# A change to a kernel

A Trainium2 kernel in raw Bass. Each change is traced through the code before it is run; then its result is given, and at the end why.

## The inputs

From the reference program:

~~~python
D_MODEL = 1024
BATCH = 1
SEQ = 512
DEPTH = 1
RWKV_HEAD = 64
RWKV_WIDTH = D_MODEL
RWKV_HEADS = RWKV_WIDTH // RWKV_HEAD
DECAY_LORA = 64
ICLR_LORA = 64
VALUE_LORA = 32
GATE_LORA = 128
RWKV_GN_EPS = 64e-5
MAMBA_EXPAND = 2
MAMBA_INNER = MAMBA_EXPAND * D_MODEL
MAMBA_HEAD = 64
MAMBA_HEADS = MAMBA_INNER // MAMBA_HEAD
MAMBA_GROUPS = 4
MAMBA_STATE = 128
MAMBA_CONV = 4
SSD_CHUNK = 128
MAMBA_XBC = MAMBA_INNER + 2 * MAMBA_GROUPS * MAMBA_STATE
RWKV_COLS = 3 * RWKV_WIDTH + DECAY_LORA + ICLR_LORA + GATE_LORA
MAMBA_COLS = MAMBA_INNER + MAMBA_XBC + MAMBA_HEADS
GATE_COLS = 2 * D_MODEL
IN_COLS = RWKV_COLS + MAMBA_COLS + GATE_COLS
N_EXPERT_GROUPS = 4
EXPERTS_PER_GROUP = 8
N_EXPERTS = N_EXPERT_GROUPS * EXPERTS_PER_GROUP
TOP_K_INNER = 2
EXPERT_FF = D_MODEL // 2
EXPERT_BLOCK = 256
NORM_EPS = 1e-6
kernel_name = 'hybrid_rwkv7_mamba2_hmoe_block'
~~~

The reference program's inputs, by name, type and shape:

~~~text
x: float32 [1, 512, 1024]
norm1_g: float32 [1, 1024]
w_in: float32 [1, 1024, 10528]
mu_rwkv: float32 [1, 3328]
w0: float32 [1, 1024]
w_decay2: float32 [1, 64, 1024]
a0: float32 [1, 1024]
w_iclr2: float32 [1, 64, 1024]
w_gate2: float32 [1, 128, 1024]
k_k: float32 [1, 1024]
k_a: float32 [1, 1024]
r_k: float32 [1, 16, 64]
lnx_g: float32 [1, 1024]
lnx_b: float32 [1, 1024]
w_rwkv_o: float32 [1, 1024, 1024]
w_v1: float32 [0, 1024, 32]
mu_v: float32 [0, 32]
v0: float32 [0, 1024]
w_v2: float32 [0, 32, 1024]
conv_w: float32 [1, 4, 3072]
conv_b: float32 [1, 3072]
dt_bias: float32 [1, 32]
a_log: float32 [1, 32]
d_skip: float32 [1, 32]
mnorm_g: float32 [1, 2048]
w_mamba_o: float32 [1, 2048, 1024]
w_out: float32 [1, 1024, 1024]
norm2_g: float32 [1, 1024]
w_rg: float32 [1, 1024, 4]
b_rg: float32 [1, 4]
w_re: float32 [1, 1024, 32]
b_re: float32 [1, 32]
w_e1: float32 [1, 32, 1024, 512]
w_e3: float32 [1, 32, 1024, 512]
w_e2: float32 [1, 32, 512, 1024]
final_g: float32 [1024]
~~~

## The kernel

This version passes the check below. Parts that the changes do not touch are left out, as marked.

~~~python
import concourse.bass as bass
from concourse import mybir
from contextlib import ExitStack
F32 = mybir.dt.float32
I32 = mybir.dt.int32
ALU = mybir.AluOpType
ACT = mybir.ActivationFunctionType
AX = mybir.AxisListType
P = 128
D_MODEL = 1024
SEQ = 512
TILES = SEQ // P
KT = D_MODEL // P
RWKV_HEAD = 64
PAIRS = D_MODEL // P
# ... lines 16 to 18 left out
GROUPS = 4
HEADS_PER_GROUP = 8
MAMBA_HEADS = GROUPS * HEADS_PER_GROUP
# ... lines 22 to 26 left out
C_COL = B_COL + GROUPS * P
DT_COL = C_COL + GROUPS * P
GATE_COL = DT_COL + MAMBA_HEADS
N_GROUPS = 4
N_EXPERTS = 32
# ... lines 32 to 38 stand in the diff
LEVELS = 6
def hybrid_block_kernel(nc, a, out):
    ctx = ExitStack()
    with ctx:
        def sem(name):
            return ctx.enter_context(nc.semaphore(name))
        def sb(name, cols):
            return ctx.enter_context(nc.sbuf_tensor(name, [P, cols], F32))
        hT_t = sb("hT", KT * SEQ)
# ... lines 48 to 52 left out
        hT = hT_t[:, :].rearrange("p (k t) -> p k t", k=KT)
# ... lines 54 to 64 left out
        ident, head_ones, ones = kc(P), kc(P), kc(P)
# ... lines 66 to 76 left out
        oprm = kc(8)
        dt_tok = kc(TILES * MAMBA_HEADS)
        acs_tok = kc(TILES * MAMBA_HEADS)
        s_small = kc(64)
# ... lines 81 to 85 left out
        bk = [b[:, :] for b in bank]
        acs_d = nc.dram_tensor("acs_d", [MAMBA_HEADS, SEQ], F32, kind="Internal").ap()
        xs_d = nc.dram_tensor("xs_d", [XS_ROWS, D_MODEL], F32, kind="Internal").ap()
# ... lines 89 to 100 left out
        idx_i = ctx.enter_context(nc.sbuf_tensor("idx_i", [P, 2 * (P + 1)], I32))
# ... lines 102 to 134 left out
        xbcT = kb2(6 * SEQ).rearrange("p (m t) -> p m t", m=6)
        b_tk = kb2(SEQ)
        xdt = kb2(TILES * 512).rearrange("p (j n) -> p j n", j=TILES)
        xe = [kb2(512) for _ in range(2)]
        m_sb = [kb2(1024).rearrange("p (h t) -> p h t", h=8) for _ in range(2)]
        c_sb = [kb2(1024).rearrange("p (h t) -> p h t", h=8) for _ in range(2)]
        acs_bc = kb2(8 * SEQ).rearrange("p (h t) -> p h t", h=8)
        e_bc = kb2(8 * SEQ).rearrange("p (h t) -> p h t", h=8)
        state = [kb2(512) for _ in range(2)]
        s_dec = kb2(512)
# ... lines 145 to 149 left out
        SLOT = 12288
        w1_sb = [arena[:, s_ * SLOT:s_ * SLOT + 4096].rearrange("p (k n) -> p k n", k=KT) for s_ in range(2)]
        w3_sb = [arena[:, s_ * SLOT + 4096:s_ * SLOT + 8192].rearrange("p (k n) -> p k n", k=KT) for s_ in range(2)]
        w2_sb = [arena[:, s_ * SLOT + 8192:s_ * SLOT + 12288].rearrange("p (k n) -> p k n", k=FT) for s_ in range(2)]
# ... lines 154 to 159 stand in the diff
        t_b = [mg(SEQ), mg(SEQ)]
        x1_tok = ygT_t[:, :].rearrange("p (t d) -> p t d", t=TILES)
# ... lines 162 to 169 left out
        k8 = taker(ring_t)
        lg = k8(TILES * 36).rearrange("p (t n) -> p t n", t=TILES)
        g_l = lg[:, :, 0:4]
        e_l = lg[:, :, 4:36]
        rt = [k8(TILES * 32).rearrange("p (t n) -> p t n", t=TILES) for _ in range(7)]
        gs = [k8(TILES * 4).rearrange("p (t n) -> p t n", t=TILES) for _ in range(3)]
        sm = [k8(TILES) for _ in range(12)]
# ... lines 177 to 188 stand in the diff
        xs_sb = [k7(D_MODEL)[0:BLOCK] for _ in range(2)]
        xgT = k7(KT * BLOCK).rearrange("p (k s) -> p k s", k=KT)
        silu_hi = k7(EXPERT_FF)[BLOCK:2 * BLOCK]
        hid = k7(EXPERT_FF)[0:BLOCK]
        hidT = k7(FT * BLOCK).rearrange("p (k s) -> p k s", k=FT)
        y_out = [k7(D_MODEL)[0:BLOCK] for _ in range(2)]
# ... lines 195 to 213 left out
        (pool_step, z_ready, taps_act, taps_done, xbc_ready, acs_bc_in, e_bc_ready, bt_tr) = (
            sem(n) for n in "pool_step z_ready taps_act taps_done xbc_ready acs_bc_in e_bc_ready bt_tr".split())
        (bt_tok_ready, xt_tr, xdt_ready, cprm_ready, d_ready, m_exp, m_ready, cb_mm) = (
            sem(n) for n in "bt_tok_ready xt_tr xdt_ready cprm_ready d_ready m_exp m_ready cb_mm".split())
        (c_ready, ym_mm, st_mm, te_in, te_ready, xe_ready, st_ready, yskip_ready) = (
            sem(n) for n in "c_ready ym_mm st_mm te_in te_ready xe_ready st_ready yskip_ready".split())
        (yg_ready, ysq_ready, gn_mm, gn_ready, act_group, dve_group, sig_ready, merged_ready) = (
# ... lines 221 to 228 stand in the diff
            sem(n) for n in "silu_ready hid_ready hid_tr hidT_ready y2_mm ycopy_a ycopy_b yst0".split())
        (yst1, yg_in0, yg_in1, experts_done, ysum, final_ready, out_stored) = (
            sem(n) for n in "yst1 yg_in0 yg_in1 experts_done ysum final_ready out_stored".split())
        w_loaded = [sem(f"w_loaded{i}") for i in range(5)]
        slot_done = [sem(f"slot_done{i}") for i in range(5)]
        def chain(eng, step, base):
            count = [0]
            def link(ins):
                ins.then_inc(step, 1)
                count[0] += 1
                eng.wait_ge(step, base + count[0])
# ... lines 240 to 244 left out
        BASE_PAIR = [1, 1, 0, 0, 0]
        BASE_GROUP = [BASE_PAIR[i] + (PAIRS if i < 3 else 0) for i in range(5)]
# ... lines 247 to 258 left out
        E_W1, E_W3, E_W2 = a["w_e1"][0], a["w_e3"][0], a["w_e2"][0]
        block = ctx.enter_context(nc.Block())
        @block.sync
        def _(sp):
            for t in range(TILES):
                sp.dma_start(x_tok[:, t, :], a["x"][0, t * P:(t + 1) * P, :]).then_inc(x_in, 16)
            def row(dst, src, n):
                sp.dma_start(dst[0:n, :], src.rearrange("(n m) -> n m", m=P)).then_inc(rows_in, 16)
# ... lines 267 to 296 left out
            sp.wait_ge(act_pair, PAIRS)
            sp.wait_ge(pe_pair, PAIRS)
# ... lines 299 to 330 stand in the diff
                sp.dma_start(x1_tok[:, t, :], a["x"][0, t * P:(t + 1) * P, :]).then_inc(x_in, 16)
            sp.dma_start(g2_bc, a["norm2_g"].broadcast_to([P, D_MODEL])).then_inc(router_in, 16)
            sp.dma_start(gf_bc, a["final_g"].unsqueeze(0).broadcast_to([P, D_MODEL])).then_inc(router_in, 16)
            sp.dma_start(wr_sb[:, :, 0:4], a["w_rg"][0].rearrange("(k p) m -> p k m", p=P)).then_inc(router_in, 16)
# ... lines 335 to 357 stand in the diff
            sp.wait_ge(out_stored, 16 * TILES)
        @block.gpsimd
        def _(pool):
            link = chain(pool, pool_step, 0)
            nc.gpsimd.memset(zero_tile, 0.0).then_inc(zeros_ready, 1)
            nc.gpsimd.iota(idx_i[:, 0:P], pattern=[[1, P]], base=0, channel_multiplier=0).then_inc(idx_ready, 1)
# ... lines 364 to 402 left out
            def group(g):
                for j in range(TILES):
                    if j > 0:
                        if j == 1:
                            pool.wait_ge(e_bc_ready, g + 1)
                            pool.wait_ge(xbc_ready, g * 6 + 6)
                        if j == 3:
                            pool.wait_ge(ym_mm, g * 4 + 2)
                        nc.gpsimd.tensor_tensor(
                            c_sb[j % 2], e_bc[:, :, j * P:(j + 1) * P],
                            xbcT[:, 5, j * P:(j + 1) * P].unsqueeze(1).broadcast_to([P, 8, P]), ALU.mult
                        ).then_inc(c_ready, 1)
                for j in range(TILES):
                    if j == 0:
                        pool.wait_ge(z_ready, g * 4 + 4)
                    pool.wait_ge(yskip_ready, g * 4 + j + 1)
                    nc.gpsimd.tensor_tensor(y_g[:, :, j * P:(j + 1) * P],
                                            y_m4[j % 2], zs[:, :, j * P:(j + 1) * P], ALU.mult
                                            ).then_inc(yg_ready, 1)
# ... lines 422 to 432 stand in the diff
                    nc.gpsimd.indirect_dma_start(
# ... lines 434 to 454 stand in the diff
                for k in range(2):
                    if t > 0:
                        pool.wait_ge(ysum, 2 * (t - 1) + k + 1)
                    nc.gpsimd.indirect_dma_start(
                        out=y_rows[k], out_offset=None, in_=xs_d,
                        in_offset=bass.IndirectOffsetOnAxis(ap=r_i[:, k * TILES + t:k * TILES + t + 1], axis=0)
# ... lines 461 to 464 left out
        def _(act):
# ... lines 466 to 543 left out
            with act.Fori(0, PAIRS) as c:
                pair(c)
                act.wait_ge(dve_pair, c + 1)
                act.wait_ge(bm_ready, c * 7 + 7)
# ... lines 548 to 555 stand in the diff
                                         bias=cprm[:, 5 * t + 4:5 * t + 5]).then_inc(taps_act, 1)
                    if t > 0:
                        act.wait_ge(taps_done, g * 6 + t)
# ... lines 559 to 564 stand in the diff
                        nc.scalar.activation(b_tk, bk[6], ACT.Copy).then_inc(bt_tok_ready, 1)
                    wait_group(act, 6 + m, g)
                    nc.scalar.activation(zs[:, m, :], bk[(6 + m) % 4], ACT.Silu).then_inc(z_ready, 1)
                for j in range(TILES):
                    act.wait_ge(te_in, g * 4 + j + 1)
                    nc.scalar.activation(te[j % 2], te[j % 2], ACT.Exp).then_inc(te_ready, 1)
                    act.wait_ge(d_ready, g * 4 + j + 1)
                    nc.scalar.activation(m_sb[j % 2], m_sb[j % 2], ACT.Exp).then_inc(m_exp, 1)
                act.wait_ge(yg_ready, g * 4 + 4)
                act.wait_ge(dve_done_e, g + 1)
                nc.scalar.activation(ysq2, y_g.rearrange("p m t -> p (m t)"), ACT.Square).then_inc(ysq_ready, 1)
                act.wait_ge(gn_ready, g + 1)
# ... lines 577 to 585 stand in the diff
                        act.wait_ge(merged_ready, jj * 2 + u - 1)
# ... lines 587 to 590 left out
            with act.Fori(1, KT // 2) as jj:
# ... lines 592 to 599 left out
            for t in range(TILES):
                for h in range(2):
                    act.wait_ge(norm_tr, 2 * TILES + 2 * t + h + 1)
                    nc.scalar.activation(h2T[:, 4 * h:4 * h + 4, t * P:(t + 1) * P],
                                         bk[h].rearrange("p (k t) -> p k t", k=4), ACT.Copy).then_inc(h2T_ready, 1)
            act.wait_ge(r_exp_in, 1)
# ... lines 606 to 631 stand in the diff
                act.wait_ge(ms_ready, t + 3)
                nc.scalar.activation(sm[1][:, t:t + 1], sm[1][:, t:t + 1], ACT.Sqrt).then_inc(rms_ready, 1)
        @block.vector
        def _(dve):
# ... lines 636 to 718 left out
            def pair(c):
# ... lines 720 to 766 left out
                for j in range(TILES):
# ... lines 768 to 777 left out
                    for h in range(2):
# ... lines 779 to 781 left out
                        if j == 0:
                            ins = V.tensor_scalar(dst, bk[5][q, q], f, None, ALU.mult)
                        else:
                            ins = V.scalar_tensor_tensor(dst, bk[5][q, q], f, fs[q, q], ALU.mult, ALU.add)
# ... lines 786 to 810 left out
            def group(g):
# ... lines 812 to 814 left out
                for t in range(6):
# ... lines 816 to 818 left out
                    for k in range(1, TAPS):
                        x = xbcT[:, t, k:SEQ]
                        ins = V.scalar_tensor_tensor(x, bk[t % 4][:, 0:SEQ - k], cprm[:, 5 * t + 3 - k:5 * t + 4 - k], x,
                                                     ALU.mult, ALU.add)
                        if k < TAPS - 1:
                            link(ins)
                        else:
                            ins.then_inc(taps_done, 1)
                for j in range(TILES):
                    dve.wait_ge(xt_tr, g * 4 + j + 1)
                    V.tensor_tensor(xdt[:, j, :].rearrange("p (h n) -> p h n", h=8), bk[4 + j % 2].rearrange("p (h n) -> p h n", h=8),
# ... lines 830 to 836 stand in the diff
                        dve.wait_ge(ym_mm, g * 4 + j - 1)
                    V.tensor_tensor(te[j % 2], acs_bc[:, :, j * P + P - 1], at, ALU.subtract).then_inc(te_in, 1)
                    link(V.tensor_tensor(m_sb[j % 2], acs_bc[:, :, tj], at.unsqueeze(2).broadcast_to([P, 8, P]), ALU.subtract))
                    V.tensor_tensor(m_sb[j % 2], m_sb[j % 2], neg_tri.unsqueeze(1).broadcast_to([P, 8, P]), ALU.add
                                    ).then_inc(d_ready, 1)
                    if j < TILES - 1:
                        dve.wait_ge(te_ready, g * 4 + j + 1)
                        dve.wait_ge(xdt_ready, g * 4 + j + 1)
                        if j == 2:
                            dve.wait_ge(st_mm, g * 3 + 1)
                        V.tensor_tensor(xe[j % 2].rearrange("p (h n) -> p h n", h=8), xdt[:, j, :].rearrange("p (h n) -> p h n", h=8),
                                        te[j % 2].unsqueeze(2).broadcast_to([P, 8, RWKV_HEAD]), ALU.mult).then_inc(xe_ready, 1)
                    dve.wait_ge(m_exp, g * 4 + j + 1)
# ... lines 850 to 867 stand in the diff
                    if j >= 2:
# ... lines 869 to 877 stand in the diff
                dve.wait_ge(act_group, g + 1)
                link(V.reciprocal(rstd2, rstd2))
                for m in range(4):
                    ins = V.scalar_tensor_tensor(ymT_t[:, bass.ds(g * 4 * SEQ + m * SEQ, SEQ)], y_g[:, m, :], oprm[:, m:m + 1], rstd2,
                                                 ALU.mult, ALU.mult)
                ins.then_inc(dve_group, 1)
                assert link.count[0] == GROUP_STEPS
# ... lines 885 to 893 stand in the diff
                    n = jj * 2 + u
# ... lines 895 to 915 left out
            lk(V.tensor_copy(pri, idx_i[:, 0:32]))
# ... lines 917 to 924 stand in the diff
            for t in range(TILES):
                lk(V.tensor_tensor(lg[:, t, :], bk[4][:, t * 36:(t + 1) * 36], br_bc, ALU.add))
            lk(V.tensor_reduce(sm[2], g_l, AX.X, ALU.max))
            lk(V.tensor_tensor(gs[0], g_l, bc(sm[2], 4), ALU.is_equal))
            V.tensor_tensor(gs[1], g_l, bc(sm[2], 4), ALU.subtract).then_inc(r_exp_in, 1)
# ... lines 930 to 936 left out
            for k in range(2):
# ... lines 938 to 943 left out
                if k == 0:
                    lk(V.tensor_scalar(rt[3], oh, -3.0 * BIG, None, ALU.mult))
                    lk(V.tensor_tensor(rt[0], rt[0], rt[3], ALU.add))
            V.tensor_tensor(rt[3], rt[1], rt[2], ALU.add).then_inc(sel_ready, 1)
            V.tensor_tensor(sm[5], sm[7], sm[6], ALU.subtract).then_inc(r_exp_in, 1)
# ... lines 949 to 970 stand in the diff
            lk(V.tensor_scalar(sm[9], sm[5], 1.0, None, ALU.add))
# ... lines 972 to 980 stand in the diff
                    w = i * 2 + u
                    dve.wait_ge(silu_ready, w + 1)
                    V.tensor_tensor(hid, silu_hi, bk[2 * u + 1][BLOCK:P, :], ALU.mult).then_inc(hid_ready, 1)
                    if not first:
                        dve.wait_ge(YST[u], i * 16)
# ... lines 986 to 996 stand in the diff
                for k in range(2):
# ... lines 998 to 1007 left out
        def _(pe):
            T = nc.tensor
            def mm(dst, lhsT, rhs, start, stop):
                return T.matmul(dst, lhsT, rhs, start=start, stop=stop, skip_group_check=True)
            def project(dst, slot, src, uses, m=P):
                pe.wait_ge(w_loaded[slot], uses)
                for k in range(KT):
                    last = mm(dst, ring[slot][:, k, 0:m], src[:, k, :], k == 0, k == KT - 1)
                last.then_inc(slot_done[slot], 1)
# ... lines 1017 to 1042 left out
            def pair(c, more):
# ... lines 1044 to 1110 left out
                for j in range(TILES):
                    tj = slice(j * P, (j + 1) * P)
# ... lines 1113 to 1145 left out
            for i in range(3):
                project(bk[i], i, hT, (1 + BASE_PAIR[i]) * 16)
            with pe.Fori(0, PAIRS - 1) as c:
                pair(c, True)
                pe.wait_ge(dve_pair, c + 1)
# ... lines 1151 to 1163 stand in the diff
                    last = T.transpose(bk[6][:, tj], xbcT[:, 4, tj], ident)
                last.then_inc(bt_tr, 1)
                for j in range(TILES):
                    tj = slice(j * P, (j + 1) * P)
                    if j >= 2:
                        pe.wait_ge(xdt_ready, g * 4 + j - 1)
                    for m in range(4):
# ... lines 1171 to 1190 stand in the diff
                        pe.wait_ge(st_ready, g * 3 + j)
                    if j >= 2:
                        pe.wait_ge(yskip_ready, g * 4 + j - 1)
                    for h in range(8):
                        half, m = h % 2, h // 2
                        dst = bk[4 + j % 2][half * 64:half * 64 + 64, m * P:(m + 1) * P]
                        hs = slice(h * RWKV_HEAD, (h + 1) * RWKV_HEAD)
                        last = mm(dst, xdt[:, j, hs], m_sb[j % 2][:, h, :], m == 0, j == 0)
# ... lines 1199 to 1204 stand in the diff
                last.then_inc(gn_mm, 1)
# ... lines 1206 to 1216 stand in the diff
                        pe.wait_ge(merged_ready, jj * 2 + u - 1)
                    for s in range(5):
# ... lines 1219 to 1224 stand in the diff
            merge_products(0, True)
            with pe.Fori(1, KT // 2) as jj:
                merge_products(jj, False)
            pe.wait_ge(merged_ready, KT)
# ... lines 1229 to 1251 left out
            for t in range(TILES):
                o = bk[5][:, t * 32:(t + 1) * 32]
                mm(o, tri2[:, 0:P], rt[3][:, t, :], True, t == 0)
                for t2 in range(t):
                    mm(o, ones, rt[3][:, t2, :], False, t2 == t - 1)
# ... lines 1257 to 1286 stand in the diff
                    for k in range(FT):
# ... lines 1288 to 1296 stand in the diff
def kernel(**inputs):
    import numpy as np
# ... lines 1299 to 1309 left out
~~~

## The check

Each version is built for the chip and then run in the instruction-level simulator with its race detector on. The run must end, and the outputs must be finite and agree with the reference within bounds. A version can fail by a data race, a semaphore race, a deadlock, NaN or inf, wrong values, a read of memory that it has not written, or a refusal by the build. The simulator fills memory that was never written with NaN and refuses most reads of bytes that still belong to an earlier tile.

## Change 1, to the kernel above

~~~diff
--- before.py
+++ after.py
@@ -32,7 +32,8 @@
 EXPERT_FF = 512
 FT = EXPERT_FF // P
 BLOCK = 64
-MAX_BLOCKS = 2 * SEQ // BLOCK + N_EXPERTS
+MAX_EXTRA = 2 * SEQ // BLOCK
+MAX_BLOCKS = N_EXPERTS + MAX_EXTRA
 XS_ROWS = (MAX_BLOCKS + 2) * BLOCK
 KAPPA = 0.6065306597126334
 BIG = 1.0e30
@@ -154,6 +155,7 @@
         merged = arena[:, SLOT + 8192:SLOT + 12288].rearrange("p (k t) -> p k t", k=KT)
         w_out_sb = arena[:, SLOT:SLOT + 8192].rearrange("p (k n) -> p k n", k=KT)
         mg = taker(arena)
+        mg(8192)
         sg_a = [mg(SEQ), mg(SEQ)]
         sg_b = [mg(SEQ), mg(SEQ)]
         t_a = [mg(SEQ), mg(SEQ)]
@@ -177,12 +179,12 @@
         thr = k8(32 * 8).rearrange("p (n b) -> p n b", n=32)
         over = k8(32 * 8).rearrange("p (n b) -> p n b", n=32)
         pri = k8(32)
-        nblk, incl, row0 = k8(32), k8(32), k8(32)
+        extra, incl, away, home = k8(32), k8(32), k8(32), k8(32)
         ones32 = k8(32)
         r_f = [k8(TILES), k8(TILES)]
-        item_w = k8(MAX_BLOCKS)
+        item_w = k8(MAX_EXTRA)
         item_f = k8(MAX_BLOCKS + 2)
-        item_c = k8(MAX_BLOCKS * 32).rearrange("p (w n) -> p w n", w=MAX_BLOCKS)
+        item_c = k8(MAX_EXTRA * 32).rearrange("p (w n) -> p w n", w=MAX_EXTRA)
         r_i = ctx.enter_context(nc.sbuf_tensor("r_i", [P, 2 * TILES], I32))
         item_i = ctx.enter_context(nc.sbuf_tensor("item_i", [P, MAX_BLOCKS + 2], I32))
         k7 = taker(ymT_t)
@@ -221,8 +223,8 @@
             sem(n) for n in "yg_ready ysq_ready gn_mm gn_ready act_group dve_group sig_ready merged_ready".split())
         (w_out_in, router_in, out_mm, x1_done, h2_ready, h2T_ready, logit_mm, r_exp_in) = (
             sem(n) for n in "w_out_in router_in out_mm x1_done h2_ready h2T_ready logit_mm r_exp_in".split())
-        (r_exp, sel_ready, pos_mm, scattered, items_out, w1_in0, w1_in1, w3_in0) = (
-            sem(n) for n in "r_exp sel_ready pos_mm scattered items_out w1_in0 w1_in1 w3_in0".split())
+        (r_exp, sel_ready, pos_mm, scattered, rows_out, items_out, w1_in0, w1_in1, w3_in0) = (
+            sem(n) for n in "r_exp sel_ready pos_mm scattered rows_out items_out w1_in0 w1_in1 w3_in0".split())
         (w3_in1, w2_in0, w2_in1, xb_in0, xb_in1, xg_tr, xg_ready, h13_mm) = (
             sem(n) for n in "w3_in1 w2_in0 w2_in1 xb_in0 xb_in1 xg_tr xg_ready h13_mm".split())
         (silu_ready, hid_ready, hid_tr, hidT_ready, y2_mm, ycopy_a, ycopy_b, yst0) = (
@@ -299,32 +301,42 @@
             sp.wait_ge(bm_ready, PAIRS * 7)
             sp.wait_ge(acs_stored, 16)
             def load_group(g, first):
-                sp.dma_start(acs_bc, acs_d[bass.ds(g * HEADS_PER_GROUP, HEADS_PER_GROUP), :].unsqueeze(0)
-                             .broadcast_to([P, HEADS_PER_GROUP, SEQ])).then_inc(acs_bc_in, 16)
                 for t in range(10):
                     s = t % 5
                     if not first or t >= 5 or s < 3:
                         sp.wait_ge(slot_done[s], g * 2 + BASE_GROUP[s] + t // 5)
                     col, step = GROUP_COLS[t]
                     sp.dma_start(ring[s], w_cols(w_in, 0, g * step + col)).then_inc(w_loaded[s], 16)
+                    if t == 3:
+                        if not first:
+                            sp.wait_ge(m_exp, g * TILES)
+                        sp.dma_start(acs_bc, acs_d[bass.ds(g * HEADS_PER_GROUP, HEADS_PER_GROUP), :].unsqueeze(0)
+                                     .broadcast_to([P, HEADS_PER_GROUP, SEQ])).then_inc(acs_bc_in, 16)
             load_group(0, True)
             with sp.Fori(1, GROUPS) as g:
-                sp.wait_ge(yg_ready, g * TILES)
-                sp.wait_ge(dve_group, g)
-                sp.wait_ge(act_group, g)
                 load_group(g, False)
-            with sp.Fori(0, KT) as j:
+            def load_merge(j):
                 for s, (name, kt0, col) in enumerate(MERGE_MATS):
                     sp.wait_ge(slot_done[s], j + BASE_MERGE[s])
                     sp.dma_start(ring[s], w_cols(a[name][0], kt0, j * P + col)).then_inc(w_loaded[s], 16)
+            load_merge(0)
             sp.wait_ge(dve_group, GROUPS)
             sp.wait_ge(act_group, GROUPS)
             sp.wait_ge(yg_ready, GROUPS * TILES)
             sp.wait_ge(gn_mm, GROUPS)
+            with sp.Fori(1, KT) as j:
+                load_merge(j)
             for h in range(2):
                 sp.dma_start(w_out_sb[:, :, h * 512:(h + 1) * 512],
                              a["w_out"][0][:, h * 512:(h + 1) * 512].rearrange("(k p) m -> p k m", p=P)
                              ).then_inc(w_out_in, 16)
+            W1_IN, W3_IN, W2_IN = [w1_in0, w1_in1], [w3_in0, w3_in1], [w2_in0, w2_in1]
+            def load_w13(e, u):
+                sp.dma_start(w1_sb[u], E_W1[bass.ds(e, 1)].rearrange("o (p k) n -> p (o k) n", k=KT)).then_inc(W1_IN[u], 16)
+                sp.dma_start(w3_sb[u], E_W3[bass.ds(e, 1)].rearrange("o (p k) n -> p (o k) n", k=KT)).then_inc(W3_IN[u], 16)
+            def load_w2(e, u):
+                sp.dma_start(w2_sb[u], E_W2[bass.ds(e, 1)].rearrange("o (p k) n -> p (o k) n", k=FT)).then_inc(W2_IN[u], 16)
+            load_w13(0, 0)
             for s in range(5):
                 wait_merge(sp, s, KT - 1)
             for t in range(TILES):
@@ -335,23 +347,21 @@
             sp.dma_start(wr_sb[:, :, 4:36], a["w_re"][0].rearrange("(k p) m -> p k m", p=P)).then_inc(router_in, 16)
             sp.dma_start(br_bc[:, 0:4], a["b_rg"].broadcast_to([P, 4])).then_inc(router_in, 16)
             sp.dma_start(br_bc[:, 4:36], a["b_re"].broadcast_to([P, 32])).then_inc(router_in, 16)
-            sp.wait_ge(items_out, 2)
-            n_pairs = sp.value_load(item_i[0:1, MAX_BLOCKS:MAX_BLOCKS + 1], min_val=8, max_val=MAX_BLOCKS // 2)
-            W1_IN, W3_IN, W2_IN = [w1_in0, w1_in1], [w3_in0, w3_in1], [w2_in0, w2_in1]
-            def load_expert(w, u, first):
-                e = sp.value_load(item_i[0:1, bass.ds(w, 1)], min_val=0, max_val=N_EXPERTS - 1)
-                if not first:
+            sp.wait_ge(merged_ready, KT)
+            load_w2(0, 0)
+            sp.wait_ge(out_mm, 8)
+            load_w13(1, 1)
+            load_w2(1, 1)
+            sp.wait_ge(items_out, 1)
+            last_pair = sp.value_load(item_i[0:1, MAX_BLOCKS:MAX_BLOCKS + 1], min_val=N_EXPERTS // 2 - 1, max_val=MAX_BLOCKS // 2 - 1)
+            with sp.Fori(1, last_pair + 1) as i:
+                for u in range(2):
+                    w = i * 2 + u
+                    e = sp.value_load(item_i[0:1, bass.ds(w, 1)], min_val=0, max_val=N_EXPERTS - 1)
                     sp.wait_ge(h13_mm, w - 1)
-                sp.dma_start(w1_sb[u], E_W1[bass.ds(e, 1)].rearrange("o (p k) n -> p (o k) n", k=KT)).then_inc(W1_IN[u], 16)
-                sp.dma_start(w3_sb[u], E_W3[bass.ds(e, 1)].rearrange("o (p k) n -> p (o k) n", k=KT)).then_inc(W3_IN[u], 16)
-                if not first:
+                    load_w13(e, u)
                     sp.wait_ge(y2_mm, w - 1)
-                sp.dma_start(w2_sb[u], E_W2[bass.ds(e, 1)].rearrange("o (p k) n -> p (o k) n", k=FT)).then_inc(W2_IN[u], 16)
-            for u in range(2):
-                load_expert(u, u, True)
-            with sp.Fori(1, n_pairs) as i:
-                for u in range(2):
-                    load_expert(i * 2 + u, u, False)
+                    load_w2(e, u)
             for t in range(TILES):
                 sp.wait_ge(final_ready, t + 1)
                 sp.dma_start(out[0, t * P:(t + 1) * P, :], x1_tok[:, t, :]).then_inc(out_stored, 16)
@@ -422,11 +432,8 @@
             y_m4 = [y_m.rearrange("p (m t) -> p m t", m=4), y_m_b.rearrange("p (m t) -> p m t", m=4)]
             with pool.Fori(0, GROUPS) as g:
                 group(g)
-                pool.wait_ge(dve_group, g + 1)
-                pool.wait_ge(act_group, g + 1)
-                pool.wait_ge(gn_mm, g + 1)
             pool.wait_ge(xs_zeroed, 16 * (XS_ROWS // P))
-            pool.wait_ge(items_out, 1)
+            pool.wait_ge(rows_out, 2)
             pool.wait_ge(h2_ready, TILES)
             for k in range(2):
                 for t in range(TILES):
@@ -434,21 +441,27 @@
                         out=xs_d, out_offset=bass.IndirectOffsetOnAxis(ap=r_i[:, k * TILES + t:k * TILES + t + 1], axis=0),
                         in_=h2_tok[:, t, :], in_offset=None).then_inc(scattered, 16)
             pool.wait_ge(scattered, 16 * 2 * TILES)
-            pool.wait_ge(items_out, 2)
+            pool.wait_ge(items_out, 1)
             pool.wait_ge(h2T_ready, 2 * TILES)
             pool.wait_ge(logit_mm, TILES)
-            n_pairs = pool.value_load(item_i[0:1, MAX_BLOCKS:MAX_BLOCKS + 1], min_val=8, max_val=MAX_BLOCKS // 2)
+            last_pair = pool.value_load(item_i[0:1, MAX_BLOCKS:MAX_BLOCKS + 1], min_val=N_EXPERTS // 2 - 1, max_val=MAX_BLOCKS // 2 - 1)
             XB_IN, YST = [xb_in0, xb_in1], [yst0, yst1]
             pool.dma_start(xs_sb[0], xs_d[0:BLOCK, :]).then_inc(XB_IN[0], 16)
             pool.dma_start(xs_sb[1], xs_d[BLOCK:2 * BLOCK, :]).then_inc(XB_IN[1], 16)
-            with pool.Fori(0, n_pairs) as i:
+            pool.wait_ge(xg_tr, 1)
+            pool.dma_start(xs_sb[0], xs_d[2 * BLOCK:3 * BLOCK, :]).then_inc(XB_IN[0], 16)
+            def expert_pair(i, last):
                 for u in range(2):
                     w = i * 2 + u
-                    pool.wait_ge(xg_tr, w + 1)
-                    pool.dma_start(xs_sb[u], xs_d[bass.ds((w + 2) * BLOCK, BLOCK), :]).then_inc(XB_IN[u], 16)
+                    if not (last and u == 1):
+                        pool.wait_ge(xg_tr, w + 2)
+                        pool.dma_start(xs_sb[1 - u], xs_d[bass.ds((w + 3) * BLOCK, BLOCK), :]).then_inc(XB_IN[1 - u], 16)
                     pool.wait_ge(ycopy_a, w + 1)
                     pool.wait_ge(ycopy_b, w + 1)
                     pool.dma_start(xs_d[bass.ds(w * BLOCK, BLOCK), :], y_out[u]).then_inc(YST[u], 16)
+            with pool.Fori(0, last_pair) as i:
+                expert_pair(i, False)
+            expert_pair(last_pair, True)
             pool.wait_ge(experts_done, 1)
             YG = [yg_in0, yg_in1]
             for t in range(TILES):
@@ -548,8 +561,6 @@
                 act.wait_ge(pe_pair, c + 1)
             def group(g):
                 act.wait_ge(cprm_ready, g + 1)
-                act.wait_ge(acs_bc_in, g * 16 + 16)
-                nc.scalar.activation(e_bc, acs_bc, ACT.Exp).then_inc(e_bc_ready, 1)
                 for t in range(6):
                     wait_group(act, t, g)
                     nc.scalar.activation(xbcT[:, t, :], bk[t % 4], ACT.Identity, scale=cprm[:, 5 * t + 3:5 * t + 4],
@@ -559,6 +570,8 @@
                         nc.scalar.activation(xbcT[:, t - 1, :], xbcT[:, t - 1, :], ACT.Silu).then_inc(xbc_ready, 1)
                 act.wait_ge(taps_done, g * 6 + 6)
                 nc.scalar.activation(xbcT[:, 5, :], xbcT[:, 5, :], ACT.Silu).then_inc(xbc_ready, 1)
+                act.wait_ge(acs_bc_in, g * 16 + 16)
+                nc.scalar.activation(e_bc, acs_bc, ACT.Exp).then_inc(e_bc_ready, 1)
                 for m in range(4):
                     if m == 2:
                         act.wait_ge(bt_tr, g + 1)
@@ -577,9 +590,7 @@
                 nc.scalar.activation(rstd2, rstd2, ACT.Sqrt).then_inc(act_group, 1)
             with act.Fori(0, GROUPS) as g:
                 group(g)
-                act.wait_ge(dve_group, g + 1)
-                act.wait_ge(yg_ready, g * TILES + TILES)
-                act.wait_ge(gn_mm, g + 1)
+            act.wait_ge(dve_group, GROUPS)
             def gates(jj, first):
                 for u in range(2):
                     if not first:
@@ -606,26 +617,31 @@
             nc.scalar.activation(gs[1], gs[1], ACT.Exp).then_inc(r_exp, 1)
             act.wait_ge(r_exp_in, 2)
             nc.scalar.activation(sm[5], sm[5], ACT.Exp).then_inc(r_exp, 1)
-            act.wait_ge(items_out, 2)
+            act.wait_ge(items_out, 1)
             act.wait_ge(scattered, 16 * 2 * TILES)
-            n_pairs = act.value_load(item_i[0:1, MAX_BLOCKS:MAX_BLOCKS + 1], min_val=8, max_val=MAX_BLOCKS // 2)
+            last_pair = act.value_load(item_i[0:1, MAX_BLOCKS:MAX_BLOCKS + 1], min_val=N_EXPERTS // 2 - 1, max_val=MAX_BLOCKS // 2 - 1)
             YST = [yst0, yst1]
-            def expert_pair(i, first):
+            def copy_rows(w):
+                act.wait_ge(xg_tr, w + 1)
+                nc.scalar.activation(xgT, bk[6].rearrange("p (k s) -> p k s", k=KT), ACT.Copy).then_inc(xg_ready, 1)
+            def expert_pair(i, first, last):
                 for u in range(2):
                     w = i * 2 + u
-                    act.wait_ge(xg_tr, w + 1)
-                    nc.scalar.activation(xgT, bk[6].rearrange("p (k s) -> p k s", k=KT), ACT.Copy).then_inc(xg_ready, 1)
                     act.wait_ge(h13_mm, w + 1)
                     nc.scalar.activation(silu_hi, bk[2 * u][0:BLOCK, :], ACT.Silu).then_inc(silu_ready, 1)
+                    if not (last and u == 1):
+                        copy_rows(w + 1)
                     act.wait_ge(hid_tr, w + 1)
                     nc.scalar.activation(hidT, bk[7][:, 0:FT * BLOCK].rearrange("p (k s) -> p k s", k=FT), ACT.Copy).then_inc(hidT_ready, 1)
                     if not first:
                         act.wait_ge(YST[u], i * 16)
                     act.wait_ge(y2_mm, w + 1)
                     nc.scalar.activation(y_out[u][:, 0:512], bk[4][0:BLOCK, :], ACT.Copy).then_inc(ycopy_a, 1)
-            expert_pair(0, True)
-            with act.Fori(1, n_pairs) as i:
-                expert_pair(i, False)
+            copy_rows(0)
+            expert_pair(0, True, False)
+            with act.Fori(1, last_pair) as i:
+                expert_pair(i, False, False)
+            expert_pair(last_pair, False, True)
             for t in range(TILES):
                 act.wait_ge(ysum, 2 * t + 2)
                 done(act, nc.scalar.activation(sq_row, x1_tok[:, t, :], ACT.Square, accum_out=sm[0][:, t:t + 1]), sumsq_ready, 2 * TILES + t + 1)
@@ -830,7 +846,7 @@
                                     dt_tok[:, bass.ds(g * 8 + j * MAMBA_HEADS, 8)].unsqueeze(2).broadcast_to([P, 8, RWKV_HEAD]),
                                     ALU.mult).then_inc(xdt_ready, 1)
                 dve.wait_ge(acs_bc_in, g * 16 + 16)
-                for j in range(TILES):
+                def decays(j):
                     tj = slice(j * P, (j + 1) * P)
                     at = acs_tok[:, bass.ds(g * 8 + j * MAMBA_HEADS, 8)]
                     if j >= 2:
@@ -850,18 +866,21 @@
                     dve.wait_ge(cb_mm, g * 4 + j + 1)
                     V.tensor_tensor(m_sb[j % 2], m_sb[j % 2], bk[6][:, 0:P].unsqueeze(1).broadcast_to([P, 8, P]), ALU.mult
                                     ).then_inc(m_ready, 1)
-                    if j < TILES - 1:
-                        dve.wait_ge(st_mm, g * 3 + j + 1)
-                        if j == 0:
-                            V.tensor_copy(state[1], bk[7]).then_inc(st_ready, 1)
-                        else:
-                            if j == 1:
-                                dve.wait_ge(e_bc_ready, g + 1)
-                            dve.wait_ge(st_ready, g * 3 + j)
-                            link(V.tensor_tensor(s_dec.rearrange("p (h n) -> p h n", h=8),
-                                                      state[j % 2].rearrange("p (h n) -> p h n", h=8),
-                                                      e_bc[:, :, j * P + P - 1].unsqueeze(2).broadcast_to([P, 8, RWKV_HEAD]), ALU.mult))
-                            V.tensor_tensor(state[(j + 1) % 2], s_dec, bk[7], ALU.add).then_inc(st_ready, 1)
+                def next_state(j):
+                    dve.wait_ge(st_mm, g * 3 + j + 1)
+                    if j == 0:
+                        V.tensor_copy(state[1], bk[7]).then_inc(st_ready, 1)
+                        return
+                    if j == 1:
+                        dve.wait_ge(e_bc_ready, g + 1)
+                    dve.wait_ge(st_ready, g * 3 + j)
+                    link(V.tensor_tensor(s_dec.rearrange("p (h n) -> p h n", h=8),
+                                         state[j % 2].rearrange("p (h n) -> p h n", h=8),
+                                         e_bc[:, :, j * P + P - 1].unsqueeze(2).broadcast_to([P, 8, RWKV_HEAD]), ALU.mult))
+                    if j == 2:
+                        dve.wait_ge(ym_mm, g * 4 + 2)
+                    V.tensor_tensor(state[(j + 1) % 2], s_dec, bk[7], ALU.add).then_inc(st_ready, 1)
+                def skip(j):
                     dve.wait_ge(ym_mm, g * 4 + j + 1)
                     if j == 0:
                         dve.wait_ge(xbc_ready, g * 6 + 4)
@@ -869,9 +888,17 @@
                         dve.wait_ge(yg_ready, g * 4 + j - 1)
                     ym = [y_m, y_m_b][j % 2]
                     for m in range(4):
-                        ins = V.scalar_tensor_tensor(ym[:, m * P:(m + 1) * P], xbcT[:, m, tj], oprm[:, 4 + m:5 + m],
+                        ins = V.scalar_tensor_tensor(ym[:, m * P:(m + 1) * P], xbcT[:, m, j * P:(j + 1) * P], oprm[:, 4 + m:5 + m],
                                                      bk[4 + j % 2][:, m * P:(m + 1) * P], ALU.mult, ALU.add)
                     ins.then_inc(yskip_ready, 1)
+                decays(0)
+                next_state(0)
+                for j in range(TILES - 1):
+                    decays(j + 1)
+                    if j < TILES - 2:
+                        next_state(j + 1)
+                    skip(j)
+                skip(TILES - 1)
                 V.memset(s_small[:, 59:60], 0.0).then_inc(dve_done_e, 1)
                 dve.wait_ge(gn_mm, g + 1)
                 V.tensor_scalar(rstd2, bk[6], 1.0 / 512, 1e-5, ALU.mult, ALU.add).then_inc(gn_ready, 1)
@@ -885,9 +912,6 @@
             with dve.Fori(0, GROUPS) as g:
                 group(g)
                 dve.wait_ge(dve_group, g + 1)
-                dve.wait_ge(act_group, g + 1)
-                dve.wait_ge(yg_ready, g * TILES + TILES)
-                dve.wait_ge(gn_mm, g + 1)
             with dve.Fori(0, KT // 2) as jj:
                 link = chain(dve, dve_step, jj * MERGE_STEPS + steps + PAIRS * PAIR_STEPS + GROUPS * GROUP_STEPS)
                 for u in range(2):
@@ -917,8 +941,10 @@
             lk(V.tensor_scalar(pri, pri, -1.0, 32.0, ALU.mult, ALU.add))
             lk(V.memset(ones32, 1.0))
             for b in range(8):
-                lk(V.memset(thr[:, :, b], float(b * BLOCK)))
-            lk(V.tensor_copy(item_w, idx_i[:, 0:MAX_BLOCKS]))
+                lk(V.memset(thr[:, :, b], float((b + 1) * BLOCK)))
+            lk(V.tensor_copy(item_w, idx_i[:, 0:MAX_EXTRA]))
+            lk(V.tensor_copy(item_f[0:1, 0:N_EXPERTS], idx_i[0:1, 0:N_EXPERTS]))
+            lk(V.tensor_scalar(home, idx_i[:, 0:32], float(BLOCK), None, ALU.mult))
             bc = lambda x, n: x.unsqueeze(2).broadcast_to([P, TILES, n])
             row = lambda x, n: x.unsqueeze(1).broadcast_to([P, TILES, n])
             dve.wait_ge(logit_mm, TILES)
@@ -949,22 +975,28 @@
             dve.wait_ge(pos_mm, 1)
             lk(V.tensor_copy(rt[4].rearrange("p t n -> p (t n)"), bk[5][:, 0:P]))
             lk(V.tensor_tensor(over, bk[6][:, 0:32].unsqueeze(2).broadcast_to([P, 32, 8]), thr, ALU.is_gt))
-            lk(V.tensor_reduce(nblk, over, AX.X, ALU.add))
-            lk(V.tensor_tensor_scan(incl, ones32, nblk, 0.0, ALU.mult, ALU.add))
-            lk(V.tensor_tensor(row0, incl, nblk, ALU.subtract))
-            lk(V.tensor_scalar(row0, row0, float(BLOCK), None, ALU.mult))
-            lk(V.tensor_tensor(rt[4], rt[4], row(row0, 32), ALU.add))
+            lk(V.tensor_reduce(extra, over, AX.X, ALU.add))
+            lk(V.tensor_tensor_scan(incl, ones32, extra, 0.0, ALU.mult, ALU.add))
+            lk(V.tensor_tensor(away, incl, extra, ALU.subtract))
+            lk(V.tensor_scalar(away, away, float(BLOCK), float((N_EXPERTS - 1) * BLOCK), ALU.mult, ALU.add))
+            lk(V.tensor_tensor(away, away, home, ALU.subtract))
+            lk(V.tensor_scalar(rt[6], rt[4], float(BLOCK), None, ALU.is_ge))
+            lk(V.tensor_tensor(rt[6], rt[6], row(away, 32), ALU.mult))
+            lk(V.tensor_tensor(rt[4], rt[4], row(home, 32), ALU.add))
+            lk(V.tensor_tensor(rt[4], rt[4], rt[6], ALU.add))
             for k in range(2):
                 lk(V.tensor_tensor(rt[5], rt[4], rt[1 + k], ALU.mult))
                 lk(V.tensor_reduce(r_f[k], rt[5], AX.X, ALU.add))
-                lk(V.tensor_copy(r_i[:, k * TILES:(k + 1) * TILES], r_f[k]))
-            V.memset(s_small[:, 58:59], 0.0).then_inc(items_out, 1)
-            lk(V.tensor_tensor(item_c[0:1], incl[0:1].unsqueeze(1).broadcast_to([1, MAX_BLOCKS, 32]),
-                               item_w[0:1].unsqueeze(2).broadcast_to([1, MAX_BLOCKS, 32]), ALU.is_le))
-            lk(V.tensor_reduce(item_f[0:1, 0:MAX_BLOCKS], item_c[0:1], AX.X, ALU.add))
-            lk(V.tensor_scalar(item_f[0:1, 0:MAX_BLOCKS], item_f[0:1, 0:MAX_BLOCKS], float(N_EXPERTS - 1), None, ALU.min))
+                ins = V.tensor_copy(r_i[:, k * TILES:(k + 1) * TILES], r_f[k])
+                ins.then_inc(rows_out, 1)
+            lk(V.tensor_tensor(item_c[0:1], incl[0:1].unsqueeze(1).broadcast_to([1, MAX_EXTRA, 32]),
+                               item_w[0:1].unsqueeze(2).broadcast_to([1, MAX_EXTRA, 32]), ALU.is_le))
+            lk(V.tensor_reduce(item_f[0:1, N_EXPERTS:MAX_BLOCKS], item_c[0:1], AX.X, ALU.add))
+            lk(V.tensor_scalar(item_f[0:1, N_EXPERTS:MAX_BLOCKS], item_f[0:1, N_EXPERTS:MAX_BLOCKS],
+                               float(N_EXPERTS - 1), None, ALU.min))
             lk(V.tensor_scalar(item_w[0:1], item_w[0:1], incl[0:1, 31:32], None, ALU.is_lt))
-            lk(V.tensor_reduce(item_f[0:1, MAX_BLOCKS:MAX_BLOCKS + 1], item_w[0:1, 0::2], AX.X, ALU.add))
+            lk(V.tensor_reduce(s_small[0:1, 56:57], item_w[0:1, 0::2], AX.X, ALU.add))
+            lk(V.tensor_scalar(item_f[0:1, MAX_BLOCKS:MAX_BLOCKS + 1], s_small[0:1, 56:57], float(N_EXPERTS // 2 - 1), None, ALU.add))
             V.tensor_copy(item_i[0:1, 0:MAX_BLOCKS + 1], item_f[0:1, 0:MAX_BLOCKS + 1]).then_inc(items_out, 1)
             dve.wait_ge(r_exp, 2)
             lk(V.tensor_reduce(sm[4], gs[1], AX.X, ALU.add))
@@ -972,9 +1004,9 @@
             lk(V.tensor_tensor(sm[9], sm[9], sm[4], ALU.mult))
             lk(V.reciprocal(sm[10], sm[9]))
             lk(V.tensor_tensor(sm[11], sm[10], sm[5], ALU.mult))
-            dve.wait_ge(items_out, 2)
+            dve.wait_ge(items_out, 1)
             dve.wait_ge(scattered, 16 * 2 * TILES)
-            n_pairs = dve.value_load(item_i[0:1, MAX_BLOCKS:MAX_BLOCKS + 1], min_val=8, max_val=MAX_BLOCKS // 2)
+            last_pair = dve.value_load(item_i[0:1, MAX_BLOCKS:MAX_BLOCKS + 1], min_val=N_EXPERTS // 2 - 1, max_val=MAX_BLOCKS // 2 - 1)
             YST = [yst0, yst1]
             def expert_pair(i, first):
                 for u in range(2):
@@ -986,11 +1018,11 @@
                     dve.wait_ge(y2_mm, w + 1)
                     V.tensor_copy(y_out[u][:, 512:1024], bk[5][BLOCK:P, :]).then_inc(ycopy_b, 1)
             expert_pair(0, True)
-            with dve.Fori(1, n_pairs) as i:
+            with dve.Fori(1, last_pair + 1) as i:
                 expert_pair(i, False)
             for u in range(2):
-                dve.wait_ge(YST[u], n_pairs * 16)
-                dve.wait_ge([xb_in0, xb_in1][u], n_pairs * 16 + 16)
+                dve.wait_ge(YST[u], last_pair * 16 + 16)
+                dve.wait_ge([xb_in0, xb_in1][u], last_pair * 16 + 32)
             V.memset(s_small[:, 57:58], 0.0).then_inc(experts_done, 1)
             YG = [yg_in0, yg_in1]
             for t in range(TILES):
@@ -1151,13 +1183,12 @@
                 pe.wait_ge(act_pair, c + 1)
                 pe.wait_ge(bm_ready, c * 7 + 7)
             pair(PAIRS - 1, False)
-            def group(g):
-                def tile(t):
-                    if t >= 4:
-                        pe.wait_ge(taps_done, g * 6 + t - 3)
-                    project(bk[t % 4], t % 5, hT, (g * 2 + BASE_GROUP[t % 5] + t // 5 + 1) * 16)
-                for t in range(8):
-                    tile(t)
+            def group_tile(g, t):
+                project(bk[t % 4], t % 5, hT, (g * 2 + BASE_GROUP[t % 5] + t // 5 + 1) * 16)
+            def group(g, more):
+                for t in range(4, 8):
+                    pe.wait_ge(taps_done, g * 6 + t - 3)
+                    group_tile(g, t)
                 pe.wait_ge(xbc_ready, g * 6 + 5)
                 for j in range(TILES):
                     tj = slice(j * P, (j + 1) * P)
@@ -1171,20 +1202,19 @@
                         last = T.transpose(bk[4 + j % 2][:, m * P:(m + 1) * P], xbcT[:, m, tj], ident)
                     last.then_inc(xt_tr, 1)
                 for t in (8, 9):
-                    tile(t)
-                pe.wait_ge(bt_tok_ready, g + 1)
-                pe.wait_ge(xbc_ready, g * 6 + 6)
-                pe.wait_ge(xdt_ready, g * 4 + 4)
-                for j in range(TILES):
-                    tj = slice(j * P, (j + 1) * P)
+                    pe.wait_ge(taps_done, g * 6 + t - 3)
+                    group_tile(g, t)
+                def scores(j):
                     if j > 0:
                         pe.wait_ge(m_ready, g * 4 + j)
+                    tj = slice(j * P, (j + 1) * P)
                     mm(bk[6][:, 0:P], xbcT[:, 4, tj], xbcT[:, 5, tj], True, True).then_inc(cb_mm, 1)
-                    if j < TILES - 1:
-                        pe.wait_ge(xe_ready, g * 3 + j + 1)
-                        if j > 0:
-                            pe.wait_ge(st_ready, g * 3 + j)
-                        mm(bk[7], b_tk[:, tj], xe[j % 2], True, True).then_inc(st_mm, 1)
+                def state_part(j):
+                    pe.wait_ge(xe_ready, g * 3 + j + 1)
+                    if j > 0:
+                        pe.wait_ge(st_ready, g * 3 + j)
+                    mm(bk[7], b_tk[:, j * P:(j + 1) * P], xe[j % 2], True, True).then_inc(st_mm, 1)
+                def outputs(j):
                     pe.wait_ge(m_ready, g * 4 + j + 1)
                     if j > 0:
                         pe.wait_ge(c_ready, g * 3 + j)
@@ -1199,6 +1229,24 @@
                         if j > 0:
                             last = mm(dst, state[j % 2][:, hs], c_sb[j % 2][:, h, :], False, True)
                     last.then_inc(ym_mm, 1)
+                def next_tile(t):
+                    if more:
+                        pe.wait_ge(z_ready, g * 4 + [3, 4, 1, 2][t])
+                        group_tile(g + 1, t)
+                pe.wait_ge(bt_tok_ready, g + 1)
+                pe.wait_ge(xbc_ready, g * 6 + 6)
+                pe.wait_ge(xdt_ready, g * 4 + 4)
+                scores(0)
+                next_tile(0)
+                state_part(0)
+                for j in range(TILES - 1):
+                    scores(j + 1)
+                    outputs(j)
+                    if j < TILES - 2:
+                        next_tile(j + 1)
+                        state_part(j + 1)
+                outputs(TILES - 1)
+                next_tile(3)
                 pe.wait_ge(ysq_ready, g + 1)
                 for m in range(4):
                     last = mm(bk[6], ones, ysq2[:, m * SEQ:(m + 1) * SEQ], m == 0, m == 3)
@@ -1206,11 +1254,11 @@
             pe.wait_ge(dve_pair, PAIRS)
             pe.wait_ge(act_pair, PAIRS)
             pe.wait_ge(bm_ready, PAIRS * 7)
-            with pe.Fori(0, GROUPS) as g:
-                group(g)
-                pe.wait_ge(dve_group, g + 1)
-                pe.wait_ge(act_group, g + 1)
-                pe.wait_ge(yg_ready, g * TILES + TILES)
+            for t in range(4):
+                group_tile(0, t)
+            with pe.Fori(0, GROUPS - 1) as g:
+                group(g, True)
+            group(GROUPS - 1, False)
             def merge_products(jj, first):
                 for u in range(2):
                     if not first:
@@ -1219,6 +1267,8 @@
                         uses = (jj * 2 + u + BASE_MERGE[s] + 1) * 16
                         src = [ygT, hT, hT, ymT[:, 0:KT], ymT[:, KT:2 * KT]][s]
                         pe.wait_ge(w_loaded[s], uses)
+                        if first and u == 0 and s == 3:
+                            pe.wait_ge(dve_group, GROUPS)
                         for k in range(KT):
                             last = mm(bk[4 * u + min(s, 3)], ring[s][:, k, :], src[:, k, :], k == 0 and s < 4, k == KT - 1 and s != 3)
                         last.then_inc(slot_done[s], 1)
@@ -1257,30 +1307,37 @@
             for t in range(TILES):
                 last = mm(bk[6][:, 0:32], ones, rt[3][:, t, :], t == 0, t == TILES - 1)
             last.then_inc(pos_mm, 1)
-            pe.wait_ge(items_out, 2)
-            n_pairs = pe.value_load(item_i[0:1, MAX_BLOCKS:MAX_BLOCKS + 1], min_val=8, max_val=MAX_BLOCKS // 2)
+            pe.wait_ge(items_out, 1)
+            last_pair = pe.value_load(item_i[0:1, MAX_BLOCKS:MAX_BLOCKS + 1], min_val=N_EXPERTS // 2 - 1, max_val=MAX_BLOCKS // 2 - 1)
             W1_IN, W3_IN, W2_IN, XB_IN = [w1_in0, w1_in1], [w3_in0, w3_in1], [w2_in0, w2_in1], [xb_in0, xb_in1]
-            def expert_pair(i, first):
+            def rows_in_block(w, u, seen):
+                pe.wait_ge(XB_IN[u], seen)
+                for k in range(KT):
+                    last = mm(bk[6][:, k * BLOCK:(k + 1) * BLOCK], xs_sb[u][:, k::KT], ident[0:BLOCK, 0:BLOCK], True, True)
+                last.then_inc(xg_tr, 1)
+            def first_products(w, u, seen):
+                pe.wait_ge(xg_ready, w + 1)
+                pe.wait_ge(W1_IN[u], seen)
+                pe.wait_ge(W3_IN[u], seen)
+                for k in range(KT):
+                    mm(bk[2 * u][0:BLOCK, :], xgT[:, k, :], w1_sb[u][:, k, :], k == 0, k == KT - 1)
+                    last = mm(bk[2 * u + 1][BLOCK:P, :], xgT[:, k, :], w3_sb[u][:, k, :], k == 0, k == KT - 1)
+                last.then_inc(h13_mm, 1)
+            def expert_pair(i, first, last):
                 for u in range(2):
                     w = i * 2 + u
-                    seen = (i + 1) * 16
-                    pe.wait_ge(XB_IN[u], seen)
-                    for k in range(KT):
-                        last = mm(bk[6][:, k * BLOCK:(k + 1) * BLOCK], xs_sb[u][:, k::KT], ident[0:BLOCK, 0:BLOCK], True, True)
-                    last.then_inc(xg_tr, 1)
-                    pe.wait_ge(xg_ready, w + 1)
-                    pe.wait_ge(W1_IN[u], seen)
-                    pe.wait_ge(W3_IN[u], seen)
-                    for k in range(KT):
-                        mm(bk[2 * u][0:BLOCK, :], xgT[:, k, :], w1_sb[u][:, k, :], k == 0, k == KT - 1)
-                        last = mm(bk[2 * u + 1][BLOCK:P, :], xgT[:, k, :], w3_sb[u][:, k, :], k == 0, k == KT - 1)
-                    last.then_inc(h13_mm, 1)
+                    more = not (last and u == 1)
+                    next_seen = (i + 1 + u) * 16
+                    if more:
+                        rows_in_block(w + 1, 1 - u, next_seen)
                     pe.wait_ge(hid_ready, w + 1)
                     for k in range(FT):
                         last = mm(bk[7][:, k * BLOCK:(k + 1) * BLOCK], hid[:, k::FT], ident[0:BLOCK, 0:BLOCK], True, True)
                     last.then_inc(hid_tr, 1)
+                    if more:
+                        first_products(w + 1, 1 - u, next_seen)
                     pe.wait_ge(hidT_ready, w + 1)
-                    pe.wait_ge(W2_IN[u], seen)
+                    pe.wait_ge(W2_IN[u], (i + 1) * 16)
                     if not first or u > 0:
                         pe.wait_ge(ycopy_a, w)
                         pe.wait_ge(ycopy_b, w)
@@ -1288,9 +1345,12 @@
                         mm(bk[4][0:BLOCK, :], hidT[:, k, :], w2_sb[u][:, k, 0:512], k == 0, k == FT - 1)
                         last = mm(bk[5][BLOCK:P, :], hidT[:, k, :], w2_sb[u][:, k, 512:1024], k == 0, k == FT - 1)
                     last.then_inc(y2_mm, 1)
-            expert_pair(0, True)
-            with pe.Fori(1, n_pairs) as i:
-                expert_pair(i, False)
+            rows_in_block(0, 0, 16)
+            first_products(0, 0, 16)
+            expert_pair(0, True, False)
+            with pe.Fori(1, last_pair) as i:
+                expert_pair(i, False, False)
+            expert_pair(last_pair, False, True)
 _INS = ['x', 'norm1_g', 'w_in', 'mu_rwkv', 'w0', 'w_decay2', 'a0', 'w_iclr2', 'w_gate2', 'k_k', 'k_a', 'r_k', 'lnx_g',
         'lnx_b', 'w_rwkv_o', 'conv_w', 'conv_b', 'dt_bias', 'a_log', 'd_skip', 'mnorm_g', 'w_mamba_o', 'w_out', 'norm2_g',
         'w_rg', 'b_rg', 'w_re', 'b_re', 'w_e1', 'w_e3', 'w_e2', 'final_g']
~~~

### Trace

1. Hunks in order.
- Constants: MAX_EXTRA = 16, MAX_BLOCKS = 32 + 16 = 48 (was 16 + 32 = 48), XS_ROWS = 3200.
- `mg(8192)` moves the merge scratch (8 × 512 columns) from arena 0..4096 to 8192..12288.
- Router tiles: `extra, incl, away, home`; `item_w`, `item_c` shrink.
- `rows_out` added to the names.
- SP: the `acs_bc` load moves behind tile 3; per-group waits go; merge 0 loads early; expert 0 and 1 weights prefetched; loop to `last_pair`.
- Pool: group waits go, `rows_out` 2, `xs_sb` loads one block earlier.
- ACT: `e_bc` later, group waits go, `copy_rows` pipelined.
- DVE: decays/next_state/skip reordered; new block numbering.
- PE: next group's tiles 0..3 prefetched into banks 0..3; expert stages pipelined.

2. Names and space. The tuple has nine names and nine strings. Ring tiles: +32 columns, −32 for `item_w`, −1024 for `item_c`, so they shrink.

3. Can prefetched tiles hit banks 0..3 while they are read? `next_tile(t)` waits `z_ready, g * 4 + [3, 4, 1, 2][t]`. ACT reads z in bank (6+m)%4 = 2, 3, 0, 1 for m = 0..3. Bank 0 is free at 3, bank 1 at 4, bank 2 at 1, bank 3 at 2. Earlier tap reads are covered by `taps_done` up to 6, awaited before tiles 8 and 9. In the next group tile 4 (bank 0) waits `taps_done` g*6+1, tile 9 waits g*6+6. Every bank matches its reader.

4. Weights for prefetch. SP, group g+1, t = 0 waits for slot 0's t = 5 use; t = 3 for t = 8. These are issued before `sp.wait_ge(m_exp, g * TILES)`, so `next_tile(3)` is not behind that wait. The fourth `m_exp` of group g depends on d_ready, which needs none of tiles 4..9 of the next group. No cycle.

5. Is `acs_bc` still read when reloaded? The fourth m_exp follows d_ready from `decays(3)`, and te_in from its te subtraction. ACT's `e_bc` read posts `e_bc_ready`, awaited in `next_state(1)`, ahead of `decays(3)`. All readers precede the load.

6. The reordered group by hand.
PE: scores0, tile0, state0, scores1, outputs0, tile1, state1, scores2, outputs1, tile2, state2, scores3, outputs2, outputs3, tile3.
DVE: d0, n0, d1, n1, skip0, d2, n2, skip1, d3, skip2, skip3.
- n0 needs st_mm 1: state0 needs xe_ready 1, from d0, and tile0 needs z_ready 3, which ACT gives before any te work.
- d1 needs cb_mm 2: scores1 needs m_ready 1. n1 needs st_mm 2: st_ready 1 and xe_ready 2 are given.
- d2 needs ym_mm 1, cb_mm 3; scores2 needs m_ready 2. n2 needs st_mm 3 and ym_mm 2; outputs1 needs c_ready 1 and st_ready 1, with no yskip.
- outputs2 needs yskip 1; outputs3 needs yskip 2, st_ready 3, m_ready 4. skip1 precedes d3, so both arrive.
The sequence ends without a cycle.

7. Overwrites in that order. `state[1]` is rewritten by n2 after ym_mm 2, when outputs1 has read it. m_sb[j%2] for j ≥ 2 waits ym_mm j−1. xe[0] at j = 2 waits st_mm 1. bk[7] is rewritten only after st_ready j. bk[6] scores follow m_ready. y_m for j ≥ 2 waits yg_ready j−1. The link count is four from decays and two from next_state, as in the removed loop, so the GROUP_STEPS assertion is unaffected.

8. Removed group-end waits.
- ACT writes xbcT and zs for g+1 after gn_ready, which follows gn_mm, ysq_ready and yg_ready 4: PE and Pool readers are done. For e_bc, DVE's reads are covered by dve_done_e.
- PE writes bk[6] with B transposes after xbc_ready g*6+5 of the new group, hence after gn_ready, DVE's read of bk[6]. Banks 4 and 5 lie behind the same chain.
- Pool writes y_g after yskip of the new group, which DVE posts after waiting `dve_group, g + 1`.
- Pool writes c_sb after the new e_bc_ready, so after gn_mm. Each missing wait is implied.
DVE lines 812 to 814, which may refill cprm and oprm, are left out.

9. Merge start. PE writes banks 0..3 after ysq_ready, behind z_ready 4. ymT is first read at s = 3, with `pe.wait_ge(dve_group, GROUPS)`; u = 1 (banks 4..7) follows it. ACT waits dve_group before writing scratch over xe[1] and m_sb. `load_merge(0)` touches only the ring behind slot_done.

10. Do weight prefetches trample the arena? Expert 0 w1/w3 cover 0..8192, issued after dve_group, act_group, yg and gn_mm; scratch now starts at 8192. w2_sb[0] covers 8192..12288, after merged_ready KT. Expert 1 covers 12288..24576, which is w_out_sb and merged, after out_mm 8. Whether the router's own tiles at lines 162 to 169 lie in the arena is left out.

11. Numbering. extra counts c > 64(b+1): c = 64 gives 0, 65 gives 1, 512 gives 7. For pos < 64, row = home + pos. For pos ≥ 64, row = pos + 64·excl + 31·64 = (32+excl)·64 + pos − 64. Block 32 + w takes the expert with incl ≤ w counted. Since ceil(c/64)−1 < c/64, total extra is at most 15. last_pair = 15 + ceil(total/2): 15 at least, 23 at most, within the bounds. item_f 0..31 come from the iota, 32..47 and 48 from reductions, all before the int copy. The rt[4] test precedes adding home. Prior uses of rt[6] and s_small column 56 are partly left out. int32 input to a VectorE multiply is converted to fp32, and these values are exact, as the Trainium skill's "VectorE: DVE Perf Modes" states.

12. `rows_out` counts 2, one per r_i copy, so the scatter has both; items_out is now posted once and every printed wait asks 1.

13. Expert rows. Pool loads blocks 0, 1, then 2 after xg_tr 1. w = 0: xg_tr 2, block 3 to xs_sb[1]. w = 1: xg_tr 3, block 4 to xs_sb[0]. Last, L = 23: w = 46 loads block 49, rows 3136..3199, the end of xs_d; w = 47 skips. Each XB_IN receives L + 2 loads, matching `last_pair * 16 + 32`. xg_tr asked at most 2L+2, its total.

14. Expert pipeline. PE transposes block w+1 into bk[6] after xg_ready w+1. ACT overwrites xgT after h13_mm w+1. First products w+1 write the banks of w−1, released by hid_ready w. silu_hi for w+1 follows h13_mm w+2, itself after hid_ready w+1; hid is rewritten after hid_tr. hidT is rewritten after y2_mm.
Weights: PE needs block 2i+2 during pair i, u = 1; SP loads it after h13_mm 2i+1, its previous stop being y2_mm 2i. Both are met, so no cycle. XB_IN seen: block 1 asks 16, block 2 asks 32, block 3 asks 32. All agree.
Final pair: PE and ACT skip the successor at u = 1; DVE loops to last_pair + 1.

15. Weighing. No printed line gives a failure. The riskiest new access is the prefetched projection into banks 0..3, closed by `z_ready, g * 4 + [3, 4, 1, 2][t]`; next is the early expert weight load into the arena, closed for the printed buffers by step 10 but resting on hidden aliases. The forecast is a pass.

Verdict before the run: it passes the check (chance of passing: 83 in 100).

### Result

The version deadlocked.

~~~text
DeadlockException: Deadlock detected!
simulate(): machine quiescent with 9 timeline(s) still parked — deadlock:
  Core 0: PE waits for ACT, ACT waits for PE.
  The program has branches, so an instruction said to be still to come may never run.
  Core 0: PE is stuck at I-4154 (EventSemaphore, just before kernel.py:1043): hidT_ready (Sem232) is 1 and must be >= 2. ACT I-1110 (Activation, kernel.py:635) would add 1, but comes 1 instruction after I-1108, where ACT is stuck; 4 more instructions would add to it.
  Core 0: ACT is stuck at I-1108 (Activation, kernel.py:626): xg_tr (Sem226) is 2 and must be >= 3. PE I-4181 (Matmult, kernel.py:1043) would add 1, but comes 20 instructions after I-4154, where PE is stuck; 1 more instruction would add to it.
  Core 0: DVE is stuck at I-2263 (TensorCopy, kernel.py:1019): y2_mm (Sem233) is 1 and must be >= 2. PE I-4163 (Matmult, kernel.py:1043) would add 1, but comes 9 instructions after I-4154, where PE is stuck; 4 more instructions would add to it.
  Core 0: SP is stuck at I-367 (DMACopy, kernel.py:338): y2_mm (Sem233) is 1 and must be >= 2. PE I-4163 (Matmult, kernel.py:1043) would add 1, but comes 9 instructions after I-4154, where PE is stuck; 4 more instructions would add to it.
  Core 0: PL is stuck at I-4375 (FusedRegOps, just before kernel.py:458): xg_tr (Sem226) is 2 and
~~~

## Trying a fix

PE waits at w = 1 for hidT_ready 2; ACT's copy for that follows `copy_rows(2)`, parked for xg_tr 3. PE has posted only 2: `rows_in_block(0, 0, 16)` and block 1. In PE's `expert_pair(i, first, last)`, the new parameter `last` shares its name with the matmul result. At u = 0 `last = mm(...)` replaces False by an instruction object, so at u = 1 `more = not (last and u == 1)` is False in every pair. Block 2 gets neither transpose nor first products. DVE and SP wait behind this for y2_mm 2; Pool's xg_tr line is cut. The flag needs its own name; dropping ACT's copy instead would lose the block. The printed Pool and ACT versions do not reassign `last`, and PE `group` does not reassign `more`.

~~~diff
--- before.py
+++ after.py
@@ -1324,8 +1324,8 @@
                     last = mm(bk[2 * u + 1][BLOCK:P, :], xgT[:, k, :], w3_sb[u][:, k, :], k == 0, k == KT - 1)
                 last.then_inc(h13_mm, 1)
-            def expert_pair(i, first, last):
+            def expert_pair(i, first, final):
                 for u in range(2):
                     w = i * 2 + u
-                    more = not (last and u == 1)
+                    more = not (final and u == 1)
                     next_seen = (i + 1 + u) * 16
                     if more:
~~~

At w = 1 PE now transposes block 2, posts xg_tr 3, and ACT goes on to hidT_ready 2. Block 2 asks XB_IN[0] for 32, which Pool's load after xg_tr 1 gives; SP loads its weights after h13_mm 1 and y2_mm 1. Totals come to 2L + 2 for xg_tr and L + 2 loads per XB_IN. No count or space changes. The remaining risk is a fault hidden behind the stop: wrong block rows, or an arena alias in left-out lines. Chance of passing: 88 in 100.

The patched version passed the check.

The pass confirms the name clash: with `final`, PE emits block 2 and the following pairs run to the end within the check. It was not run on a chip. The patch cures the fault and gives up no part of the change. It writes no new wait, but PE's stream now holds the waits of the stages that were missing. One wording is too wide: `last = mm(...)` "replaces False" holds for the pairs before the last; in `expert_pair(last_pair, False, True)` it replaces True. "No count or space changes" holds for space and for the counts written in the waits, but not for what PE posts: its `xg_tr` total rises from L + 2 to 2L + 2.

## Why change 1 failed

The rule is Python's name binding, read in the code: assigning to a parameter replaces its value for the rest of the call, and both values of `u` are built in one call. Before the change the parameter was `first`, which the body never assigned, and each stage transposed its own block. A chip would hang too: the built streams hold a circular wait, and the Trainium skill's "Debugging Trainium Hangs" lists unsatisfiable semaphore waits among the causes of hangs.

The trace in hindsight. Step 14 went wrong around "Final pair: PE and ACT skip the successor at u = 1". That is true of the final pair, but PE skips the successor there in every pair. The step took the flag's name as its value and never evaluated `more = not (last and u == 1)` on a second trip. The line `last.then_inc(hid_tr, 1)` stands in the same function as the parameter `last`, so tracing pair 0 at `u == 1` with real values would have shown the skip.

Step 14's claim that PE needs block 2i+2 during pair i is false of the built program for the same reason. So are its "Both are met, so no cycle" and its "block 2 asks 32": PE never asks for block 2, and the cycle is there. The step's sentences on PE's transpose and first products of block w+1 do not hold for odd w.

Step 13 is wrong too: "xg_tr asked at most 2L+2, its total". PE emits one transpose group before the pairs and one per pair, so the total is L + 2, against 2L + 2 asked. Step 15's "No printed line gives a failure" falls with them. The XB_IN and xs_d arithmetic of step 13 holds for the intended order, which the patched version restores.

To carry over. When a function gains a parameter, check whether its body assigns the same name before a later read; in an unrolled loop, evaluate what reads it on the second trip too. Then count the increments each engine actually emits against the waits of its partner.
